# SSM front phase: ada-modulation row scaling and u block stores moved from GpSimd to ScalarE, with the opening loads and sums of the scan phase reordered

A Trainium2 kernel in raw Bass, reviewed for correctness before it was run.

## The reference

~~~python
import math
import jax, jax.numpy as jnp
from jax import lax
import numpy as np
D_MODEL = 1024
BATCH = 1
SEQ = 4096
DEPTH = 2
N_MIXERS = 2
N_SSM_LAYERS = (DEPTH + 1) // 2
N_CONV_LAYERS = DEPTH // 2
SSM_WIDTH = D_MODEL
SSM_GROUP = 16
SSM_GROUPS = SSM_WIDTH // SSM_GROUP
SSM_STATE = 64
SSM_CHUNK = 128
DT_MIN = 0.001
DT_MAX = 0.1
CONV_WIDTH = D_MODEL
CONV_K = 3
N_GROUPS = 4
EXPERTS_PER_GROUP = 8
N_EXPERTS = N_GROUPS * EXPERTS_PER_GROUP
TOP_K = 2
D_EXPERT = D_MODEL // 2
RMS_EPS = 1e-6
kernel_name = 'hybrid_s5_shortconv_hier_moe'
def rmsnorm(x, g):
    x32 = x.astype(jnp.float32)
    y = x32 * lax.rsqrt(jnp.mean(x32 * x32, axis=-1, keepdims=True) + RMS_EPS)
    return (y * g.astype(jnp.float32)).astype(x.dtype)
def modulate(h, shift, scale):
    return h * (1 + scale[:, None, :]) + shift[:, None, :]
def _complex_affine_combine(e1, e2):
    a1r, a1i, b1r, b1i = e1
    a2r, a2i, b2r, b2i = e2
    return (a2r * a1r - a2i * a1i,
            a2r * a1i + a2i * a1r,
            a2r * b1r - a2i * b1i + b2r,
            a2r * b1i + a2i * b1r + b2i)
def s5_mixer(h, w_in, lam_re, lam_im, log_dt, b_re, b_im, c_re, c_im, d_skip, w_glu):
    f32 = jnp.float32
    bsz, seq, _ = h.shape
    u = (h @ w_in).astype(f32)
    lr, li = lam_re.astype(f32), lam_im.astype(f32)
    dt = jnp.exp(log_dt.astype(f32))[:, None]
    mag = jnp.exp(lr * dt)
    ab_re = mag * jnp.cos(li * dt)
    ab_im = mag * jnp.sin(li * dt)
    den = lr * lr + li * li
    cf_re = ((ab_re - 1) * lr + ab_im * li) / den
    cf_im = (ab_im * lr - (ab_re - 1) * li) / den
    br, bi = b_re.astype(f32), b_im.astype(f32)
    bb_re = cf_re[..., None] * br - cf_im[..., None] * bi
    bb_im = cf_re[..., None] * bi + cf_im[..., None] * br
    cr, ci = c_re.astype(f32), c_im.astype(f32)
    n_chunks = seq // SSM_CHUNK
    uc = u.reshape(bsz, n_chunks, SSM_CHUNK, SSM_GROUPS, SSM_GROUP).transpose(1, 0, 2, 3, 4)
    blk_shape = (bsz, SSM_CHUNK, SSM_GROUPS, SSM_STATE)
    a_re = jnp.broadcast_to(ab_re, blk_shape)
    a_im = jnp.broadcast_to(ab_im, blk_shape)
    def chunk_step(carry, u_blk):
        h_re, h_im = carry
        bu_re = jnp.einsum('btgk,gpk->btgp', u_blk, bb_re)
        bu_im = jnp.einsum('btgk,gpk->btgp', u_blk, bb_im)
        A_re, A_im, S_re, S_im = lax.associative_scan(
            _complex_affine_combine, (a_re, a_im, bu_re, bu_im), axis=1)
        st_re = S_re + A_re * h_re[:, None] - A_im * h_im[:, None]
        st_im = S_im + A_re * h_im[:, None] + A_im * h_re[:, None]
        y = (jnp.einsum('btgp,gkp->btgk', st_re, cr)
             - jnp.einsum('btgp,gkp->btgk', st_im, ci))
        return (st_re[:, -1], st_im[:, -1]), y
    h0 = jnp.zeros((bsz, SSM_GROUPS, SSM_STATE), f32)
    _, ys = lax.scan(chunk_step, (h0, h0), uc)
    y = ys.transpose(1, 0, 2, 3, 4).reshape(bsz, seq, SSM_WIDTH) + d_skip.astype(f32) * u
    y = jax.nn.gelu(y).astype(h.dtype)
    val, gate = jnp.split(y @ w_glu, 2, axis=-1)
    return val * jax.nn.sigmoid(gate)
def short_conv_mixer(h, w_in, conv_w, w_out):
    b_g, c_g, v = jnp.split(h @ w_in, 3, axis=-1)
    u = c_g * v
    z = lax.conv_general_dilated(
        u, conv_w[:, None, :].astype(u.dtype), window_strides=(1,),
        padding=[(CONV_K - 1, 0)], dimension_numbers=('NWC', 'WIO', 'NWC'),
        feature_group_count=CONV_WIDTH)
    return (b_g * z) @ w_out
def hier_moe(h, wg, bg, we, be, w1, w3, w2):
    f32 = jnp.float32
    bsz, seq, d = h.shape
    T = bsz * seq
    hf = h.reshape(T, d)
    g_prob = jax.nn.softmax((hf @ wg).astype(f32) + bg.astype(f32), axis=-1)
    gp, gi = lax.top_k(g_prob, 1)
    e_logits = ((hf @ we).astype(f32) + be.astype(f32)).reshape(T, N_GROUPS, EXPERTS_PER_GROUP)
    e_sel = jnp.take_along_axis(e_logits, gi[:, :, None], axis=1)[:, 0]
    ev, ei = lax.top_k(e_sel, TOP_K)
    wts = gp * jax.nn.softmax(ev, axis=-1)
    eid = gi * EXPERTS_PER_GROUP + ei
    flat_e = eid.reshape(-1)
    order = jnp.argsort(flat_e)
    tok = order // TOP_K
    sizes = jnp.bincount(flat_e, length=N_EXPERTS).astype(jnp.int32)
    xs = hf[tok]
    a = lax.ragged_dot(xs, w1, sizes)
    b = lax.ragged_dot(xs, w3, sizes)
    o = lax.ragged_dot(jax.nn.silu(a) * b, w2, sizes)
    o = o * wts.reshape(-1)[order][:, None].astype(o.dtype)
    y = jnp.zeros_like(hf).at[tok].add(o)
    return y.reshape(bsz, seq, d)
def setup_inputs(seed: int = 0) -> dict:
    f32 = jnp.float32
    key = jax.random.key(seed)
    ks = jax.random.split(key, 32)
    def nrm(k, shape, scale):
        return jax.random.normal(k, shape, f32) * scale
    n_idx = jnp.arange(SSM_STATE, dtype=f32)
    ssm_shape = (N_SSM_LAYERS, SSM_GROUPS, SSM_STATE)
    return {
        'x': nrm(ks[0], (BATCH, SEQ, D_MODEL), 1.0),
        'c': nrm(ks[1], (BATCH, D_MODEL), 1.0),
        'ada_w': nrm(ks[2], (DEPTH, D_MODEL, 6 * D_MODEL), 0.1 * D_MODEL ** -0.5),
        'ada_b': nrm(ks[3], (DEPTH, 6 * D_MODEL), 0.02),
        'norm1_g': 1.0 + nrm(ks[4], (DEPTH, D_MODEL), 0.02),
        'norm2_g': 1.0 + nrm(ks[5], (DEPTH, D_MODEL), 0.02),
        'ssm_w_in': nrm(ks[6], (N_SSM_LAYERS, D_MODEL, SSM_WIDTH), D_MODEL ** -0.5),
        'ssm_lam_re': -0.5 + nrm(ks[7], ssm_shape, 0.01),
        'ssm_lam_im': math.pi * n_idx + nrm(ks[8], ssm_shape, 0.01),
        'ssm_log_dt': jax.random.uniform(ks[9], (N_SSM_LAYERS, SSM_GROUPS), f32,
                                         math.log(DT_MIN), math.log(DT_MAX)),
        'ssm_b_re': nrm(ks[10], (N_SSM_LAYERS, SSM_GROUPS, SSM_STATE, SSM_GROUP), (2 * SSM_GROUP) ** -0.5),
        'ssm_b_im': nrm(ks[11], (N_SSM_LAYERS, SSM_GROUPS, SSM_STATE, SSM_GROUP), (2 * SSM_GROUP) ** -0.5),
        'ssm_c_re': nrm(ks[12], (N_SSM_LAYERS, SSM_GROUPS, SSM_GROUP, SSM_STATE), SSM_STATE ** -0.5),
        'ssm_c_im': nrm(ks[13], (N_SSM_LAYERS, SSM_GROUPS, SSM_GROUP, SSM_STATE), SSM_STATE ** -0.5),
        'ssm_d': nrm(ks[14], (N_SSM_LAYERS, SSM_WIDTH), 1.0),
        'ssm_w_glu': nrm(ks[15], (N_SSM_LAYERS, SSM_WIDTH, 2 * D_MODEL), SSM_WIDTH ** -0.5),
        'conv_w_in': nrm(ks[16], (N_CONV_LAYERS, D_MODEL, 3 * CONV_WIDTH), D_MODEL ** -0.5),
        'conv_w': nrm(ks[17], (N_CONV_LAYERS, CONV_K, CONV_WIDTH), CONV_K ** -0.5),
        'conv_w_out': nrm(ks[18], (N_CONV_LAYERS, CONV_WIDTH, D_MODEL), CONV_WIDTH ** -0.5),
        'moe_wg': nrm(ks[19], (DEPTH, D_MODEL, N_GROUPS), D_MODEL ** -0.5),
        'moe_bg': nrm(ks[20], (DEPTH, N_GROUPS), 0.01),
        'moe_we': nrm(ks[21], (DEPTH, D_MODEL, N_EXPERTS), D_MODEL ** -0.5),
        'moe_be': nrm(ks[22], (DEPTH, N_EXPERTS), 0.01),
        'moe_w1': nrm(ks[23], (DEPTH, N_EXPERTS, D_MODEL, D_EXPERT), D_MODEL ** -0.5),
        'moe_w3': nrm(ks[24], (DEPTH, N_EXPERTS, D_MODEL, D_EXPERT), D_MODEL ** -0.5),
        'moe_w2': nrm(ks[25], (DEPTH, N_EXPERTS, D_EXPERT, D_MODEL), D_EXPERT ** -0.5),
        'final_g': 1.0 + nrm(ks[26], (D_MODEL,), 0.02),
    }
def reference(x, c, ada_w, ada_b, norm1_g, norm2_g,
              ssm_w_in, ssm_lam_re, ssm_lam_im, ssm_log_dt, ssm_b_re, ssm_b_im,
              ssm_c_re, ssm_c_im, ssm_d, ssm_w_glu,
              conv_w_in, conv_w, conv_w_out,
              moe_wg, moe_bg, moe_we, moe_be, moe_w1, moe_w3, moe_w2, final_g):
    cond = jax.nn.silu(c)
    for i in range(DEPTH):
        mod = cond @ ada_w[i] + ada_b[i]
        sh1, sc1, g1, sh2, sc2, g2 = jnp.split(mod, 6, axis=-1)
        hn = modulate(rmsnorm(x, norm1_g[i]), sh1, sc1)
        j = i // N_MIXERS
        if i % N_MIXERS == 0:
            out = s5_mixer(hn, ssm_w_in[j], ssm_lam_re[j], ssm_lam_im[j], ssm_log_dt[j],
                           ssm_b_re[j], ssm_b_im[j], ssm_c_re[j], ssm_c_im[j],
                           ssm_d[j], ssm_w_glu[j])
        else:
            out = short_conv_mixer(hn, conv_w_in[j], conv_w[j], conv_w_out[j])
        x = x + (1 + g1)[:, None, :] * out
        hn = modulate(rmsnorm(x, norm2_g[i]), sh2, sc2)
        x = x + (1 + g2)[:, None, :] * hier_moe(hn, moe_wg[i], moe_bg[i], moe_we[i], moe_be[i],
                                                moe_w1[i], moe_w3[i], moe_w2[i])
    return rmsnorm(x, final_g)
_drawn_inputs = setup_inputs
def setup_inputs(seed=0):
    import zlib
    import numpy as np
    out = dict(_drawn_inputs(seed))
    spreads = {}
    factors = {}
    for name, (base, spread) in spreads.items():
        noise = np.random.default_rng([zlib.crc32(name.encode()), seed]).standard_normal(out[name].shape)
        drawn = base * np.exp(spread * noise) if base else spread * noise
        out[name] = __import__('jax').numpy.asarray(drawn.astype(out[name].dtype))
    for name, factor in factors.items():
        out[name] = (out[name] * factor).astype(out[name].dtype)
    return out
~~~

## The kernel before

This version passed the check below.

Parts that the change does not touch are left out, as marked.

~~~python
from contextlib import ExitStack
import numpy as np
import concourse.bass as bass
from concourse import mybir
F32 = mybir.dt.float32
F32R = mybir.dt.float32r
I32 = mybir.dt.int32
ALU = mybir.AluOpType
ACT = mybir.ActivationFunctionType
AX = mybir.AxisListType
P = 128
D = 1024
KD = D // P
T = 4096
NT = T // P
HALF = 512
L = T // P
G, S, CH = 64, 64, 16
KB = L * CH // P
SB = L // KB
BG = 4
NB = G // BG
NG, EG, NE = 4, 8, 32
FE = 512
KF = FE // P
TILES = 2 * T // P + NE - 1
SLOTS = (TILES + 1) * P
EPS = 1e-6
LINE = 512
MOD = 6 * D
# ... lines 31 to 38 left out
def at(i, s, d=0, slots=2):
    return i + (s + d) // slots, (s + d) % slots
def pairs(eng, n, body):
    body(0, True, False)
    with eng.Fori(1, n - 1) as i:
        body(i, False, False)
    body(n - 1, False, True)
def each(n, body):
    for i in range(n):
        body(i, i == 0, i == n - 1)
class Core:
    def __init__(self, nc, ctx):
        self.nc, self.ctx = nc, ctx
    def sem(self, name, n=None):
        if n is None:
            return self.nc.alloc_semaphore(name)
        return [self.nc.alloc_semaphore(f"{name}{i}") for i in range(n)]
# ... lines 56 to 58 left out
    def line_up(self, ctx, name, shape):
        if 4 * int(np.prod(shape[1:])) >= 2048:
            gap = -(-(-self.nc.sbuf_base // 32) * 32) % LINE
            if gap:
                ctx.enter_context(self.nc.sbuf_tensor(name + "_gap", [P, gap // 4], F32))
    def sb(self, ctx, name, shape, dt=F32):
        self.line_up(ctx, name, shape)
        return ctx.enter_context(self.nc.sbuf_tensor(name, shape, dt))
# ... lines 67 to 77 left out
    def ps(self, ctx, name, shape):
        return ctx.enter_context(self.nc.psum_tensor(name, shape, F32))
# ... lines 80 to 104 left out
class PartialSums:
    SLOTS = 3
    def __init__(self, core, ctx, tag, cond, w, b, out):
        self.cond, self.b, self.out = cond, b, out
        self.w = w.rearrange("(k p) (q n) -> q k p n", p=P, n=HALF)
# ... lines 110 to 113 left out
        self.acc, self.zero = core.sb(ctx, f"{tag}_ada_sum", [P, HALF]), core.sb(ctx, f"{tag}_ada_bias_row", [P, HALF])
    def load(self, pool, n):
        s = n % self.SLOTS
        pool.dma_start(self.buf[s][:], self.w[n // KD][n % KD]).then_inc(self.ld[s], 16)
    def load_bias(self, pool, q):
        pool.dma_start(self.zero[0:1, :], self.b[:, q * HALF:(q + 1) * HALF]).then_inc(self.bias, 16)
    def clear(self, pool):
        pool.memset(self.zero[:], 0.0).then_inc(self.step, 1)
        pool.wait_ge(self.step, 1)
    def start(self, pool):
        self.load_bias(pool, 0)
        for n in range(self.SLOTS):
            self.load(pool, n)
    def run(self, pool, first, end):
        for n in range(first * KD, end * KD):
            q, k, s = n // KD, n % KD, n % self.SLOTS
            pool.wait_ge(self.ld[s], 16 * (n // self.SLOTS) + 16)
            if k == 0:
                pool.wait_ge(self.bias, 16 * q + 16)
                if q >= 1:
                    pool.wait_ge(self.st, 16 * q)
            pool.tensor_scalar(self.buf[s][:], self.buf[s][:], self.cond[:, 1, k:k + 1], None, ALU.mult).then_inc(self.step, 1)
            pool.wait_ge(self.step, 2 * n + 2)
            pool.tensor_tensor(self.acc[:], self.buf[s][:], self.zero[:] if k == 0 else self.acc[:], ALU.add) \
                .then_inc(self.step, 1)
            pool.wait_ge(self.step, 2 * n + 3)
            if n + self.SLOTS < self.chunks * KD:
                self.load(pool, n + self.SLOTS)
            if k == 0 and q + 1 < self.chunks:
                self.load_bias(pool, q + 1)
            if k == KD - 1:
                pool.dma_start(self.out[q], self.acc[:]).then_inc(self.st, 16)
    def finish(self, pool):
        pool.wait_ge(self.st, 16 * self.chunks)
def load_mod(sp, mod_dram, layer, which, dst, sem):
    sp.dma_start(dst, row(mod_dram[layer:layer + 1, :], which * D, D)).then_inc(sem, 16)
def fold_scale(dve, chain, gain, scale):
    chain(dve.scalar_tensor_tensor(out=gain, in0=scale, scalar=1.0, in1=gain, op0=ALU.add, op1=ALU.mult))
def ssm_front(core, ident, x, norm_g, w_in, lam_re, lam_im, log_dt, b_re, b_im, c_re, c_im, d_skip, tab, u_stage, u_halves, u_dram, rot_dram, cond,
              c_in, ada_w, ada_b, partial):
    nc = core.nc
    TWO_PI = 2 * np.pi
    C1 = 6.28125
    C2 = float(np.float32(TWO_PI - C1))
    BLK, QUARTERS, LANES = 4, 4, 32
    FINE, COARSE = 8, L * 4 // 8
    x_view = x.rearrange("b (c t) d -> t c (b d)", t=L)
    u_view = u_dram.rearrange("g c (n f) -> n c g f", f=BLK * CH)
    ada_view = ada_w[0].rearrange("(k p) n -> k p n", p=P)
    CHUNKS = (0, 1, 2, 3, 5, 6, 7, 8, 8)
    t_ld, rows_ld, x_half, y_half = (core.sem(f"t_{n}_loaded") for n in ("lam", "rows", "b", "b_swapped"))
    t_step, rows_ready, lam_tp, lam_out = (core.sem(f"t_{n}") for n in ("dve_step", "rows_ready", "lam_turned", "lam_out"))
    c_tp, to_act, to_dve, t_done = (core.sem(f"t_{n}") for n in ("c_turned", "for_act", "from_act", "coefficients"))
    sw, skip_ld, p_step = core.sem("t_clear_step"), core.sem("t_skip_loaded"), core.sem("t_power_step")
    powers, turns = core.sem("t_powers"), core.sem("t_turns")
    rot_step, rot_ready, rot_st = core.sem("t_rot_step"), core.sem("t_rot_ready"), core.sem("t_rot_stored", 2)
    c_ld, b_ld, cond_ready = core.sem("mod_c_loaded"), core.sem("mod_b_loaded"), core.sem("mod_cond")
    m_ld, m_row, m_row_out, m_mm = core.sem("mod_w_loaded", KD), core.sem("mod_row"), core.sem("mod_row_out"), core.sem("mod_spread")
    gain_ld, shift_out = core.sem("a_gain_loaded"), core.sem("a_shift_out")
    w_ld, x_ld = core.sem("a_w_loaded", KD), core.sem("a_x_loaded", 2)
    w_hi_ready, w_ready = core.sem("a_w_hi_ready"), core.sem("a_w_split")
    step, var, std = core.sem("a_dve_step"), core.sem("a_var_ready", 2), core.sem("a_std_ready", 2)
    hn_ready = core.sem("a_hn_ready", 2)
    tp, thi, tlo = core.sem("a_transposed", 2), core.sem("a_hT_hi", 2), core.sem("a_hT_lo", 2)
    mm, ev = core.sem("a_product", 2), core.sem("a_evacuated", 2)
    blk_ready, blk_stored = core.sem("a_block_ready"), core.sem("a_block_stored", 2)
    stage_free, ones_set = core.sem("a_stage_free"), core.sem("a_ones_set")
    with ExitStack() as ctx:
        gain = core.sb(ctx, "a_gain", [P, D])
        shift, shift_at = core.sb_at(ctx, "a_shift", [P, D])
        w_raw, w_lo = core.raw_low(ctx, "a_w", [P, KD, D])
        w_hi, w_hi_at = core.sb_at(ctx, "a_w_hi", [P, KD, D], F32R)
        xb = core.sbs(ctx, "a_x", 2, [P, D])
        hn, hn_at = zip(*(core.sb_at(ctx, f"a_hn{s}", [P, D]) for s in range(2)))
        stat = core.sbs(ctx, "a_stat", 2, [P, 4])
        h_hi, h_hi_at = zip(*(core.sb_at(ctx, f"a_hT_hi{s}", [P, KD, P], F32R) for s in range(2)))
        h_lo, h_lo_at = zip(*(core.sb_at(ctx, f"a_hT_lo{s}", [P, KD, P], F32R) for s in range(2)))
        stage, stage_at = u_stage
        core.line_up(ctx, "a_ada_first", [P, D])
# ... lines 193 to 203 left out
        X, Y = (nc.alloc_sbuf_tensor_at(f"t_b{n}", [P, G, CH], F32, offset=o) for n, o in zip("xy", h_lo_at))
# ... lines 205 to 216 left out
        T_LOADS = 16 * 5
# ... lines 218 to 220 left out
        ROT_FIRST = 4
# ... lines 222 to 229 left out
        def _(sp):
            for h in range(2):
                hs = slice(h * S, h * S + S)
                sp.dma_start(X[hs], (b_re, b_im)[h][0].rearrange("g p c -> p g c")).then_inc(x_half, 16)
            for h in range(2):
                sp.dma_start(lam[0:S, h, :], lam_re[0]).then_inc(t_ld, 16)
# ... lines 236 to 243 left out
            for q in range(KD):
                sp.dma_start(piece(w_raw, q), piece(w_in[0].rearrange("(k p) n -> p k n", p=P), q)).then_inc(w_ld[q], 16)
            def load(i, s):
                sp.wait_ge(hn_ready[s], i)
                sp.dma_start(xb[s][:], x_view[2 * i + s]).then_inc(x_ld[s], 16)
# ... lines 249 to 252 left out
            load(1, 0)
            load(1, 1)
            for i in range(NT // 2):
                for s in range(2):
                    if i + 2 < NT // 2:
                        load(i + 2, s)
                    rot_store(i, s)
            for h in range(2):
                sp.wait_ge(rot_st[h], 16 * NB)
        @block.gpsimd
        def _(pool):
            c = Chain(pool, sw)
            pool.sem_inc(stage_free, 2)
            pool.memset(ones[:], 1.0).then_inc(ones_set, 1)
            c(pool.memset(tab.skip[:], 0.0))
            pool.dma_start(gain[:], row(norm_g[0:1, :], 0, D)).then_inc(gain_ld, 16)
            for i in range(4):
                pool.dma_start(tab.skip[32 * i:32 * i + CH, :], d_skip[0].rearrange("(b i c) -> i c b", i=4, c=CH)[i],
                               allow_slow_non_contiguous=True).then_inc(skip_ld, 16)
            pool.wait_ge(skip_ld, 16 * 4)
            pool.wait_ge(t_done, 1)
            pool.wait_ge(m_mm, QUARTERS)
            c = Chain(pool, p_step)
            tt, ts = pool.tensor_tensor, pool.tensor_scalar
            def unit():
# ... lines 278 to 318 left out
                dr, di = tab.pr[:, :, m + 1:2 * m + 1], tab.pi[:, :, m + 1:2 * m + 1]
                a, b = q1[:, :, 0:m], q2[:, :, 0:m]
                c(tt(dr, sr, mr, ALU.mult))
                c(tt(a, si, mi, ALU.mult))
                c(tt(di, sr, mi, ALU.mult))
                c(tt(b, si, mr, ALU.mult))
                c(tt(dr, dr, a, ALU.subtract))
                c(tt(di, di, b, ALU.add))
                m *= 2
            pool.sem_inc(powers, 1)
            later.clear(pool)
            later.start(pool)
            LAST = NT // BLK - 1
            for n in range(LAST):
                pool.wait_ge(blk_ready, BLK * n + BLK)
                pool.dma_start(u_view[n ^ 1], stage[:, n % 2, :, :]).then_inc(blk_stored[n % 2], 16)
                later.run(pool, CHUNKS[n], CHUNKS[n] + (CHUNKS[n + 1] > CHUNKS[n]))
                pool.wait_ge(blk_stored[n % 2], 16 * (n // 2) + 16)
                pool.sem_inc(stage_free, 1)
                later.run(pool, CHUNKS[n] + 1, CHUNKS[n + 1])
            later.finish(pool)
            for h in range(2):
                hs = slice(h * G // 2, (h + 1) * G // 2)
                pool.wait_ge(ev[1], NT + h + 1)
                pool.dma_start(u_view[LAST ^ 1][:, hs, :], stage[:, LAST % 2, hs, :]).then_inc(u_halves[h], 16)
        @block.vector
        def _(dve):
            c = Chain(dve, t_step)
            tt, ts, stt = dve.tensor_tensor, dve.tensor_scalar, dve.scalar_tensor_tensor
            c(dve.memset(sg[0:S, :], -1.0))
            c(dve.memset(sg[S:P, :], 1.0))
            dve.wait_ge(rows_ld, 32)
            for h in range(2):
                c(ts(crow[:, 1, :, h, :], crow[:, 0, :, 1 - h, :], -1.0, None, ALU.mult))
            c(ts(crow[:, 0, :, 1, :], crow[:, 0, :, 1, :], -1.0, None, ALU.mult))
            dve.sem_inc(rows_ready, 1)
            dve.wait_ge(lam_tp, 1)
# ... lines 356 to 410 left out
            def sum_of_squares(c, i, s):
# ... lines 412 to 415 left out
                dve.tensor_scalar(stat[s][:, 1:2], stat[s][:, 0:1], 1.0 / D, EPS, ALU.mult, ALU.add) \
                   .then_inc(var[s], 1)
            def scaled(c, i, s):
                dve.wait_ge(std[s], i + 1)
                c(dve.reciprocal(stat[s][:, 3:4], stat[s][:, 2:3]))
# ... lines 421 to 474 left out
            for k in range(KD):
                dve.wait_ge(w_hi_ready, k + 1)
                dve.tensor_tensor(piece(w_lo, k), piece(w_raw, k), piece(w_hi, k).bitcast(F32), ALU.subtract) \
                   .then_inc(w_ready, 1)
            def body(i, first, last):
                for s in range(2):
                    if not (last and s == 1):
# ... lines 482 to 488 left out
        def _(pe):
# ... lines 490 to 501 left out
            pe.wait_ge(cond_ready, 1)
            pe.wait_ge(ones_set, 1)
            pe.wait_ge(b_ld, 16)
            lanes = lambda q: slice(q * LANES, (q + 1) * LANES)
# ... lines 506 to 524 left out
            def products(i, s):
                pe.wait_ge(tlo[s], i + 2)
                pe.wait_ge(ev[s], 2 * i + 2)
                for n in range(2):
                    for k in range(KD):
                        if isinstance(i, int) and i + s == 0 and k % 2 == 0:
                            pe.wait_ge(w_ready, 4 * n + k // 2 + 1)
                        last = product(pe, pU[s][:, n, :], (h_hi[s][:, k, :], h_lo[s][:, k, :]),
                                       (w_hi[:, k, bass.ts(n, HALF)], w_lo[:, k, bass.ts(n, HALF)]),
                                       k == 0, k == KD - 1)
                    last.then_inc(mm[s], 1)
            transposes(0, 0)
            def body(i, first, last):
                for s in range(2):
                    if not (last and s == 1):
# ... lines 540 to 543 left out
        def _(act):
            act.dma_start(cond[:, 0, :], c_in.rearrange("b (k p) -> p (b k)", p=P), allow_slow_non_contiguous=True) \
               .then_inc(c_ld, 16)
            act.dma_start(bias[:], ada_b[0:1, 0:2 * D]).then_inc(b_ld, 16)
            for s in range(2):
                act.sem_inc(tlo[s], 1)
                act.sem_inc(ev[s], 2)
            act.wait_ge(c_ld, 16)
            act.activation(cond[:, 1, :], cond[:, 0, :], ACT.Silu).then_inc(cond_ready, 1)
            act.wait_ge(x_half, 32)
            for h in range(2):
# ... lines 555 to 560 left out
            act.activation(ab[:, 4, :], ab[:, 3, :], ACT.Sin)
            act.activation(ab[:, 5, :], ab[:, 3, :], ACT.Sin, scale=0.5).then_inc(to_dve, 1)
            def std_of(i, s):
                act.wait_ge(var[s], i + 1)
                act.activation(stat[s][:, 2:3], stat[s][:, 1:2], ACT.Sqrt).then_inc(std[s], 1)
            def high(i, s):
                act.wait_ge(tp[s], i + 2)
                act.wait_ge(mm[s], 2 * i + 2)
                for h in range(2):
                    act.activation(h_hi[s][:, 4 * h:4 * h + 4, :], pT[s][:, 4 * h:4 * h + 4, :], ACT.Copy) \
                       .then_inc(thi[s], 1)
            def evacuate(i, s):
                t = 2 * i + s
                act.wait_ge(stage_free, t // BLK + 1)
                for n in range(2):
                    act.wait_ge(mm[s], 2 * i + n + 3)
                    act.activation(stage_v[:, bass.ds(t // BLK % 2, 1), n * 32:n * 32 + 32, bass.ds(BLK - 1 - t % BLK, 1), :].squeeze(3).squeeze(1),
                                   pU[s][:, n, :].rearrange("p (g f) -> p g f", f=CH), ACT.Copy) \
                       .then_inc(ev[s], 1)
                act.wait_ge(ev[s], 2 * i + 4)
                act.sem_inc(blk_ready, 1)
            def split(q):
                act.wait_ge(w_ld[q], 16)
                act.activation(piece(w_hi, q), piece(w_raw, q), ACT.Copy).then_inc(w_hi_ready, 1)
            std_of(0, 0)
            act.wait_ge(m_row, 1)
            act.activation(later.zero[:], ps_row, ACT.Copy).then_inc(m_row_out, 1)
            std_of(0, 1)
            act.wait_ge(t_done, 1)
            act.wait_ge(m_mm, QUARTERS)
            act.activation(shift[:], shift_ps, ACT.Copy).then_inc(shift_out, 1)
            split(0)
            split(1)
            high(0, 0)
            for q in range(2, KD):
                split(q)
            def body(i, first, last):
                for s in range(2):
                    if not (last and s == 1):
                        high(*at(i, s, 1))
                    if not last:
                        std_of(*at(i, s, 2))
                    evacuate(i, s)
            pairs(act, NT // 2, body)
def ssm_scan(core, ident, tab, u_stage, u_halves, u_dram, rot_dram, y_dram, k_dram, partial, mod_dram):
    nc = core.nc
    LANES, PAD = 32, (SB - 1) * CH
    y_view = y_dram.rearrange("(c t) (n f) -> n c t f", t=L, f=2 * BG * CH)
    u_ld, zeroed = core.sem("s_u_loaded", BG), core.sem("s_zeroed")
    p_term, o_term = core.sem("s_p_pool_term"), core.sem("s_o_pool_term")
    p_half, o_half = core.sem("s_p_first_term"), core.sem("s_o_first_term")
    p_ready, o_ready = core.sem("s_p_table"), core.sem("s_o_table")
    ut_psum, ut_out = core.sem("s_uT_in_psum"), core.sem("s_uT_out")
    p_psum, p_out = core.sem("s_p_in_psum"), core.sem("s_p_out")
    k_psum, k_out, b_ready = core.sem("s_k_in_psum"), core.sem("s_k_out"), core.sem("s_b_ready")
    k_st, r_ld, pad_st = core.sem("s_k_stored", 2), core.sem("s_r_loaded", 2), core.sem("s_pad_stored", 2)
# ... lines 617 to 622 left out
    FIRST, SUMS = 2 * D, (MOD - 2 * D) // P
    start, diag_set = core.sem("s_dve_start"), core.sem("s_diag_set")
    with ExitStack() as ctx:
# ... lines 626 to 633 left out
        O = [core.sbs(ctx, f"s_o{b}_", BG, [P, L + 1, CH]) for b in range(2)]
        R = [core.sbs(ctx, f"s_r{b}_", BG, [P, L, CH]) for b in range(2)]
# ... lines 636 to 651 left out
        def _(sp):
            def load(i, s):
                for g in range(BG):
                    n = number(i, s, g)
                    sp.wait_ge(ut_psum, n + 1)
                    sp.dma_start(flat(us[g][:]), u_dram[bass.ds(n, 1)].squeeze(0)).then_inc(u_ld[g], 16)
            def load_rot(i, s):
                b = 2 * i + s
                sp.wait_ge(before, b + 1)
                sp.dma_start(rot[s][:].rearrange("p h g c -> p (h g c)"),
                             rot_dram[bass.ds(b, 1)].squeeze(0).rearrange("p h n -> p (h n)")).then_inc(rot_ld[s], 16)
            def toeplitz(i, s):
                b = 2 * i + s
                sp.wait_ge(k_out, b + 1)
                sp.dma_start(k_dram[s][:, PAD:], ks[s][:]).then_inc(k_st[s], 16)
                sp.wait_ge(k_st[s], 16 * i + 16)
                for g in range(BG):
                    moved = bass.AP(tensor=k_dram.tensor, offset=(s * P + g * LANES) * (PAD + L * CH),
                                    ap=[[CH, SB], [PAD + L * CH, CH], [1, L * CH]])
                    sp.dma_start(flat(R[s][g][:]), moved).then_inc(r_ld[s], 16)
            sp.wait_ge(zeroed, BG + 2)
            for s in range(2):
                sp.dma_start(k_dram[s][:, 0:PAD], pad[:]).then_inc(pad_st[s], 16)
            load_rot(0, 0)
            sp.wait_ge(u_halves[0], 16)
            load(0, 0)
            sp.dma_start(part[:].rearrange("p (q n) -> p q n", n=HALF), partial[0:SUMS * P // HALF].rearrange("q p n -> p q n")) \
              .then_inc(sum_ld, 16)
            load_rot(0, 1)
            for s in range(2):
                sp.wait_ge(pad_st[s], 16)
            toeplitz(0, 0)
            sp.wait_ge(u_halves[1], 16)
            load(0, 1)
            def body(i, first, last):
                for s in range(2):
                    if not last:
                        load(i + 1, s)
                        load_rot(i + 1, s)
                    if not (last and s == 1):
                        toeplitz(*at(i, s, 1))
            pairs(sp, NB // 2, body)
        @block.gpsimd
        def _(pool):
# ... lines 696 to 714 left out
            pool.memset(diag[:], 0.0).then_inc(zeroed, 1)
            pool.memset(ones[:], 1.0).then_inc(ones_set, 1)
            term_o(0, 0)
            term_p(0, 0)
            term_p(0, 1)
            def body(i, first, last):
                for s in range(2):
                    if not (last and s == 1):
# ... lines 723 to 727 left out
        def _(dve):
# ... lines 729 to 731 left out
            dve.sem_inc(w_ready, 2)
            def table_p(i, s, gs):
                for g in gs:
                    n = number(i, s, g)
# ... lines 736 to 739 left out
                for g in gs:
# ... lines 741 to 743 left out
                    dve.tensor_tensor(pt[g][:], pt[g][:], t2p[g][:], ALU.add).then_inc(p_ready, 1)
            def table_o(i, s, gs):
                for g in gs:
                    n = number(i, s, g)
# ... lines 748 to 806 left out
            prepare(0, 0, True, True)
            def body(i, first, last):
                for s in range(2):
                    if not (last and s == 1):
# ... lines 811 to 813 left out
        def _(act):
# ... lines 815 to 817 left out
            def prepare(i, s, g):
                n = number(i, s, g)
                act.wait_ge(ut_psum, n + BG + 1)
                act.activation(uT[s][g][:], pU[:], ACT.Copy).then_inc(ut_out, 1)
                act.wait_ge(p_psum, n + BG + 1)
                act.activation(pw[g % 2][:], pP[:], ACT.Copy).then_inc(p_out, 1)
            def feed(i, s, g):
                n = number(i, s, g)
# ... lines 826 to 828 left out
            def swap_v(i, s):
# ... lines 830 to 832 left out
                for h in range(2):
                    act.activation(vs[h * S:h * S + S], pV[s][S - h * S:P - h * S], ACT.Copy).then_inc(v_swapped, 1)
            def swap_g(i, s):
                b = 2 * i + s
                act.wait_ge(g_ready, BG * b + BG)
                act.wait_ge(before, b + 2)
                for h in range(2):
                    act.activation(gs_[h * S:h * S + S], g_[S - h * S:P - h * S], ACT.Copy).then_inc(g_swapped, 1)
            def gelu(i, s, g):
                if s == 0 and g == 0 and i >= 2:
                    act.wait_ge(y_st[i % 2], 16 * (i // 2))
                act.wait_ge(y_psum, number(i, s, g) + 2 * BG + 1)
                q = (s * BG + g) * CH
                act.activation(stage[i % 2][:, :, q:q + CH], pY[g % 2][:], ACT.Gelu_apprx_tanh).then_inc(y_out, 1)
            def store(i, lo, hi):
                act.wait_ge(y_out, 2 * BG * i + hi + 2)
                cols = slice(lo * CH, hi * CH)
                act.dma_start(y_view[i][:, :, cols], stage[i % 2][:, :, cols]).then_inc(y_st[i % 2], 16)
            def sum_copy():
                act.wait_ge(sum_psum, 1)
                act.activation(sums[:], pS[:, 0:SUMS], ACT.Copy).then_inc(sum_out, 1)
            def sum_store():
                act.wait_ge(sumT_psum, 1)
                act.activation(sumsT[:], pS[0:SUMS, SUMS:], ACT.Copy).then_inc(sumT_out, 1)
                act.wait_ge(sumT_out, 1)
                act.dma_start(mod_dram[0:1, FIRST:].rearrange("a (q n) -> (a q) n", n=P), sumsT[:]).then_inc(sum_st, 16)
            act.wait_ge(zeroed, BG + 2)
            for g in range(BG):
                lanes = slice(g * LANES, g * LANES + CH)
                act.activation(diag[lanes, :], ident[lanes, lanes], ACT.Copy).then_inc(diag_set, 1)
            for g in range(BG):
                feed(0, 0, g)
# ... lines 865 to 869 left out
            END = NB // 2 - 1
            def body(i, first, last):
                for s in range(2):
                    more = not (last and s == 1)
# ... lines 874 to 904 left out
        def _(pe):
# ... lines 906 to 955 left out
            def carry(i, s, g):
                if g == 0:
                    pe.wait_ge(before, 2 * i + s + 3)
                pe.matmul(flat(pY[g % 2][:]), sx[s][:, g, :], flat(O[s][g][:])[:, CH:], start=False, stop=True,
                          skip_group_check=True).then_inc(y_psum, 1)
            def part_sums():
                pe.wait_ge(sum_ld, 16)
                pe.wait_ge(ones_set, 1)
                for n in range(SUMS):
                    last = pe.matmul(pS[:, n:n + 1], part[:, n * P:(n + 1) * P], ones[:], start=True, stop=True)
                last.then_inc(sum_psum, 1)
            def part_turned():
                pe.wait_ge(sum_out, 1)
                pe.transpose(pS[0:SUMS, SUMS:], sums[:], ident[:]).then_inc(sumT_psum, 1)
            response(0, 0)
            states(0, 0)
            part_sums()
            def body(i, first, last):
                for s in range(2):
                    more = not (last and s == 1)
                    ii, ss = at(i, s, 1)
                    if more:
                        states(ii, ss)
                        response(ii, ss)
                    if first and s == 0:
                        part_turned()
                    for g in range(BG):
                        inside(i, s, g)
                        carry(i, s, g)
# ... lines 985 to 991 left out
NL = NG + NE
class Routes:
    B = 4
# ... lines 995 to 1001 left out
def project(core, ident, tag, layer, glu, src, w, x_view, norm_g, wg, bg, we, be, mod_dram, x1_dram, hn_dram, routes,
# ... lines 1003 to 1005 left out
    NB_ = (4 if glu else 2)
# ... lines 1007 to 1014 left out
    BT = routes.B
    r_set, r_step, r_mask, r_psum, r_out = (sem(f"route_{n}") for n in ("set", "step", "mask", "in_psum", "read"))
    pad_st = sem("pad_stored") if later is not None else None
    with ExitStack() as ctx:
# ... lines 1019 to 1048 left out
        OH = [room.take(f"oh{k}", [P, BT, NE]) for k in range(2)]
# ... lines 1050 to 1057 left out
        KQ = NB_
# ... lines 1059 to 1111 left out
        def _(pool):
# ... lines 1113 to 1121 left out
            if later is not None:
                sums.clear(pool)
                for h in range(2):
                    pool.dma_start(x1_dram[T:T + P, h * HALF:(h + 1) * HALF], sums.zero[:]).then_inc(pad_st, 16)
                pool.wait_ge(pad_st, 32)
                sums.start(pool)
# ... lines 1128 to 1130 left out
        def _(dve):
# ... lines 1132 to 1136 left out
            def finish(i, s):
                n = 2 * i + s
                c = Chain(dve, step, base + (6 if glu else 5) * n)
                dve.wait_ge(mm, NB_ * n + NB_)
                dve.wait_ge(x_ld[s], 16 * i + 16)
                if glu:
# ... lines 1143 to 1175 left out
            def choose(b):
# ... lines 1177 to 1201 left out
                dve.sem_inc(r_mask, 1)
            def place(b):
                c, tt, red = chosen, dve.tensor_tensor, dve.tensor_reduce
                now = slice(b * BT, b * BT + BT)
# ... lines 1206 to 1227 left out
            c(dve.tensor_scalar(gate1[:], gate1[:], 1.0, None, ALU.add))
            def body(i, first, last):
                for s in range(2):
                    if not (last and s == 1):
# ... lines 1232 to 1246 left out
        def _(act):
# ... lines 1248 to 1250 left out
            def high(i, s):
# ... lines 1252 to 1255 left out
                if not (isinstance(i, int) and i == 0):
                    act.wait_ge(mm, NB_ * (2 * i + s) - NB_)
                raw = pT if glu else srcb[s]
                for h in range(2):
                    act.activation(h_hi[s][:, 4 * h:4 * h + 4, :], raw[:, 4 * h:4 * h + 4, :], ACT.Copy) \
                       .then_inc(thi[s], 1)
            def gate(i, s):
                n = 2 * i + s
                act.wait_ge(var, n + 1)
                for h in range(2):
                    act.wait_ge(mm, NB_ * n + h + 1)
                    act.activation(acc[:, h, :], pM[s][:, 2 + h, :], ACT.Sigmoid).then_inc(gated, 1)
                    if h == 0 and n >= 2:
                        out_lT(*at(i, s, -2))
# ... lines 1270 to 1273 left out
            def out_lT(i, s):
                act.wait_ge(lt_psum, 2 * i + s + 1)
                act.activation(lT[0:64 + NL, :], pH[0:64 + NL, 1, :], ACT.Copy).then_inc(lt_out, 1)
            def out_h(i, s):
                n = 2 * i + s
                act.wait_ge(ht_psum, n + 2)
                act.activation(hT[:], pH[:], ACT.Copy).then_inc(ht_out, 1)
            if glu:
                act.sem_inc(var, 1)
# ... lines 1283 to 1286 left out
            for q in range(KD if glu else 0):
                act.wait_ge(w_ld[q], 16)
                act.activation(piece(w_hi, q), piece(w_raw, q), ACT.Copy).then_inc(w_hi_ready, 1)
            def body(i, first, last):
                for s in range(2):
                    if not (last and s == 1):
# ... lines 1293 to 1305 left out
        def _(pe):
# ... lines 1307 to 1314 left out
            def products(i, s, between=None):
# ... lines 1316 to 1327 left out
                for place, b in enumerate(order):
                    if glu and b == 0:
                        pe.wait_ge(out_read, n + 1)
                    for k in range(KD):
# ... lines 1332 to 1335 left out
                        if glu and isinstance(i, int) and i + s == 0 and k % KQ == 0:
                            pe.wait_ge(w_split, (place * KD + k) // KQ + 1)
                        last = product(pe, pM[s][:, b, :], (h_hi[s][:, k, :], h_lo[s][:, k, :]),
                                       (w_hi[:, k, bass.ts(b, HALF)], w_lo[:, k, bass.ts(b, HALF)]),
                                       k == 0, k == KD - 1)
                    last.then_inc(mm, 1)
            def turned_hn(i, s):
                n = 2 * i + s
# ... lines 1344 to 1369 left out
            if glu:
                turned(0, 0)
            def body(i, first, last):
                for s in range(2):
                    if glu and not (last and s == 1):
# ... lines 1375 to 1385 left out
def moe(core, ident, tag, layer, routes, table, w1, w3, w2, mod_dram, hn_dram, x1_dram, partial=None, next_w=None):
# ... lines 1387 to 1389 left out
    ZS = TILES + 3
# ... lines 1391 to 1407 left out
    with ExitStack() as ctx:
# ... lines 1409 to 1426 left out
        OH = [room.take(f"oh{k}", [P, NT, NE]) for k in range(2)]
# ... lines 1428 to 1431 left out
        B = [room.take(f"hot_lane{s}", [P, GRP, P]) for s in range(2)]
        E = [room.take(f"hot_col{s}", [P, GRP, ZS]) for s in range(2)]
        A = [room.take(f"hot_values{s}", [P, GRP, 2 * ZS]) for s in range(2)]
# ... lines 1435 to 1454 left out
        def _(sp):
# ... lines 1456 to 1463 left out
            if partial is not None:
                sp.dma_start(part[:], partial.rearrange("q p n -> p q n")).then_inc(p_ld, 16)
            sp.dma_start(flat(gate2[:]), row(mod_dram[layer:layer + 1, :], G2 * D, D)).then_inc(gate_ld, 16)
            load_w2(0, 0)
# ... lines 1468 to 1491 left out
        def _(pool):
# ... lines 1493 to 1501 left out
            def gather(t, prior):
                pool.wait_ge(xt_psum, prior) if prior is not None else pool.wait_ge(slots_ready, 1)
                pool.tensor_copy(gx[:], gidx[:, bass.ds(t, 1)]).then_inc(gi_ready, 1)
                pool.wait_ge(gi_ready, t + 1)
                pool.sem_inc(gath, 1)
# ... lines 1507 to 1509 left out
            def scatter(t):
                pool.wait_ge(o_out, 2 * t + 4)
                pool.tensor_copy(sx[:], sidx[:, bass.ds(t, 1)]).then_inc(si_ready, 1)
                pool.wait_ge(si_ready, t + 1)
                pool.sem_inc(scat, 1)
# ... lines 1515 to 1527 left out
        def _(pe):
# ... lines 1529 to 1538 left out
            if partial is not None:
                pe.wait_ge(p_ld, 16)
                pe.wait_ge(setup, 6)
                for q in range(PARTS):
                    if q >= 2:
                        pe.wait_ge(p_out, q - 1)
                    pe.matmul((pA, pB)[q % 2][0:1, :], one[:], part[:, q, :], start=True, stop=True).then_inc(p_mm, 1)
            def turn_x(t):
                pe.wait_ge(x_ld, 16 * t + 16)
# ... lines 1548 to 1620 left out
        def _(act):
            def w13_high(e, s, round_, q):
                m, k = q // W13Q, 2 * (q % W13Q)
                act.wait_ge(w13_ld[s][m][k // 4], 16 * round_ + 16)
                act.activation(W13[s][2][:, m, k:k + 2, :], W13[s][0][:, m, k:k + 2, :], ACT.Copy).then_inc(w13_hi, 1)
            def w2_split(e, t, n):
                act.wait_ge(w2_ld[n], 16 * e + 16)
                act.wait_ge(o_psum, 2 * t + n + 1)
                for k in (0, 2):
                    act.activation(w2_high[:, n, k:k + 2, :], w2_raw[:, n, k:k + 2, :], ACT.Copy).then_inc(w2_hi, 1)
            def x_high(t, q, first=False):
                act.wait_ge(xt_psum, t + 1)
                if not first:
                    act.wait_ge(b_mm, 2 * t + q - 1)
                act.activation(xT_hi[:, 4 * q:4 * q + 4, :], pX[:, 4 * q:4 * q + 4, :], ACT.Copy).then_inc(xt_hi, 1)
            def h_high(t):
                for q in range(2):
# ... lines 1638 to 1672 left out
            if partial is not None:
                for q in range(PARTS):
                    act.wait_ge(p_mm, q + 1)
                    if q >= ROWS:
                        act.wait_ge(p_st[q % ROWS], 16 * (q // ROWS))
                    act.activation(prow[:, q % ROWS, :], (pA, pB)[q % 2][0:1, :], ACT.Copy).then_inc(p_out, 1)
                    act.wait_ge(p_out, q + 1)
                    act.dma_start(mod_dram[layer + 1:layer + 2, q * HALF:(q + 1) * HALF], prow[:, q % ROWS, :]).then_inc(p_st[q % ROWS], 16)
# ... lines 1681 to 1703 left out
            if next_w is not None:
                for k in range(KD):
                    act.wait_ge(n_ld[k], 16)
                    act.activation(n_hi[:, k, :, :], n_raw[:, k, :, :], ACT.Copy).then_inc(n_high, 1)
        @block.vector
        def _(dve):
# ... lines 1710 to 1872 left out
def final_norm(core, tag, x_dram, gain_src, out):
    nc = core.nc
    W = 8
# ... lines 1876 to 1931 left out
def conv_in(core, ident, tag, x_dram, norm_g, mod_row, w_in, conv_w, hT_dram, z_dram, w_next, n_raw, n_lo, n_hi, next_at, first_w, n_src):
    nc = core.nc
    NC_, MC = 4, 2
    W = P * MC
    TB, TPB = T // HALF, HALF // P
    GROUPS = 3 * MC
# ... lines 1938 to 2248 left out
def program(nc, x, c, ada_w, ada_b, norm1_g, norm2_g, ssm_w_in, ssm_lam_re, ssm_lam_im, ssm_log_dt, ssm_b_re,
            ssm_b_im, ssm_c_re, ssm_c_im, ssm_d, ssm_w_glu, conv_w_in, conv_w, conv_w_out, moe_wg, moe_bg, moe_we,
            moe_be, moe_w1, moe_w3, moe_w2, final_g, out):
    dram = lambda name, shape, dt=F32: nc.dram_tensor(name, shape, dt).ap()
# ... lines 2253 to 2291 left out
_INS = ["x", "c", "ada_w", "ada_b", "norm1_g", "norm2_g", "ssm_w_in", "ssm_lam_re", "ssm_lam_im", "ssm_log_dt",
        "ssm_b_re", "ssm_b_im", "ssm_c_re", "ssm_c_im", "ssm_d", "ssm_w_glu", "conv_w_in", "conv_w", "conv_w_out",
        "moe_wg", "moe_bg", "moe_we", "moe_be", "moe_w1", "moe_w3", "moe_w2", "final_g"]
_OUTS = [((1, T, D), "float32")]
def kernel(**inputs):
# ... lines 2297 to 2302 left out
    for name in _INS:
        a = _np.ascontiguousarray(inputs[name])
        arrays[f"in_{name}_dram"] = a
        args.append(nc.dram_tensor(f"in_{name}_dram", a.shape, _mybir.dt.from_np(a.dtype), kind="ExternalInput").ap())
    for i, (shape, dtype) in enumerate(_OUTS):
        dt = _mybir.dt.from_np(_np.dtype(dtype))
        args.append(nc.dram_tensor(f"out_{i}_dram", shape, dt, kind="ExternalOutput").ap())
# ... lines 2310 to 2313 left out
~~~

## The change

The ada partial sums needed two GpSimd passes per weight row, a scale and an add, interleaved with block stores that GpSimd also issued. The scale becomes a ScalarE activation with a per-partition scale, spread over 21 of the 32 tiles, so GpSimd only adds and reloads. ScalarE, which already evacuates the blocks, issues their stores itself, so two handshake semaphores disappear and its tile loop is unrolled. In the scan phase, the partial-sum load, the second rotation load and the column sums move ahead of the wait for u.

~~~diff
--- before.py
+++ after.py
@@ -142,8 +142,28 @@
             if k == 0 and q + 1 < self.chunks:
                 self.load_bias(pool, q + 1)
             if k == KD - 1:
                 pool.dma_start(self.out[q], self.acc[:]).then_inc(self.st, 16)
+    def scaled(self, act, n, done):
+        s = n % self.SLOTS
+        act.wait_ge(self.ld[s], 16 * (n // self.SLOTS) + 16)
+        act.activation(self.buf[s][:], self.buf[s][:], ACT.Copy, scale=self.cond[:, 1, n % KD:n % KD + 1]).then_inc(done, 1)
+    def added(self, pool, n, done):
+        q, k, s = n // KD, n % KD, n % self.SLOTS
+        pool.wait_ge(done, n + 1)
+        if k == 0:
+            pool.wait_ge(self.bias, 16 * q + 16)
+            if q >= 1:
+                pool.wait_ge(self.st, 16 * q)
+        pool.tensor_tensor(self.acc[:], self.buf[s][:], self.zero[:] if k == 0 else self.acc[:], ALU.add) \
+            .then_inc(self.step, 1)
+        pool.wait_ge(self.step, n + 2)
+        if n + self.SLOTS < self.chunks * KD:
+            self.load(pool, n + self.SLOTS)
+        if k == 0 and q + 1 < self.chunks:
+            self.load_bias(pool, q + 1)
+        if k == KD - 1:
+            pool.dma_start(self.out[q], self.acc[:]).then_inc(self.st, 16)
     def finish(self, pool):
         pool.wait_ge(self.st, 16 * self.chunks)
 def load_mod(sp, mod_dram, layer, which, dst, sem):
     sp.dma_start(dst, row(mod_dram[layer:layer + 1, :], which * D, D)).then_inc(sem, 16)
@@ -159,9 +179,9 @@
     FINE, COARSE = 8, L * 4 // 8
     x_view = x.rearrange("b (c t) d -> t c (b d)", t=L)
     u_view = u_dram.rearrange("g c (n f) -> n c g f", f=BLK * CH)
     ada_view = ada_w[0].rearrange("(k p) n -> k p n", p=P)
-    CHUNKS = (0, 1, 2, 3, 5, 6, 7, 8, 8)
+    SUMS_FROM, SUMS_OVER, LAST = 9, 21, NT // BLK - 1
     t_ld, rows_ld, x_half, y_half = (core.sem(f"t_{n}_loaded") for n in ("lam", "rows", "b", "b_swapped"))
     t_step, rows_ready, lam_tp, lam_out = (core.sem(f"t_{n}") for n in ("dve_step", "rows_ready", "lam_turned", "lam_out"))
     c_tp, to_act, to_dve, t_done = (core.sem(f"t_{n}") for n in ("c_turned", "for_act", "from_act", "coefficients"))
     sw, skip_ld, p_step = core.sem("t_clear_step"), core.sem("t_skip_loaded"), core.sem("t_power_step")
@@ -175,10 +195,10 @@
     step, var, std = core.sem("a_dve_step"), core.sem("a_var_ready", 2), core.sem("a_std_ready", 2)
     hn_ready = core.sem("a_hn_ready", 2)
     tp, thi, tlo = core.sem("a_transposed", 2), core.sem("a_hT_hi", 2), core.sem("a_hT_lo", 2)
     mm, ev = core.sem("a_product", 2), core.sem("a_evacuated", 2)
-    blk_ready, blk_stored = core.sem("a_block_ready"), core.sem("a_block_stored", 2)
-    stage_free, ones_set = core.sem("a_stage_free"), core.sem("a_ones_set")
+    blk_stored = core.sem("a_block_stored", 2)
+    ada_scaled, ones_set = core.sem("a_ada_scaled"), core.sem("a_ones_set")
     with ExitStack() as ctx:
         gain = core.sb(ctx, "a_gain", [P, D])
         shift, shift_at = core.sb_at(ctx, "a_shift", [P, D])
         w_raw, w_lo = core.raw_low(ctx, "a_w", [P, KD, D])
@@ -261,9 +281,8 @@
                 sp.wait_ge(rot_st[h], 16 * NB)
         @block.gpsimd
         def _(pool):
             c = Chain(pool, sw)
-            pool.sem_inc(stage_free, 2)
             pool.memset(ones[:], 1.0).then_inc(ones_set, 1)
             c(pool.memset(tab.skip[:], 0.0))
             pool.dma_start(gain[:], row(norm_g[0:1, :], 0, D)).then_inc(gain_ld, 16)
             for i in range(4):
@@ -327,21 +346,11 @@
                 m *= 2
             pool.sem_inc(powers, 1)
             later.clear(pool)
             later.start(pool)
-            LAST = NT // BLK - 1
-            for n in range(LAST):
-                pool.wait_ge(blk_ready, BLK * n + BLK)
-                pool.dma_start(u_view[n ^ 1], stage[:, n % 2, :, :]).then_inc(blk_stored[n % 2], 16)
-                later.run(pool, CHUNKS[n], CHUNKS[n] + (CHUNKS[n + 1] > CHUNKS[n]))
-                pool.wait_ge(blk_stored[n % 2], 16 * (n // 2) + 16)
-                pool.sem_inc(stage_free, 1)
-                later.run(pool, CHUNKS[n] + 1, CHUNKS[n + 1])
+            for n in range(later.chunks * KD):
+                later.added(pool, n, ada_scaled)
             later.finish(pool)
-            for h in range(2):
-                hs = slice(h * G // 2, (h + 1) * G // 2)
-                pool.wait_ge(ev[1], NT + h + 1)
-                pool.dma_start(u_view[LAST ^ 1][:, hs, :], stage[:, LAST % 2, hs, :]).then_inc(u_halves[h], 16)
         @block.vector
         def _(dve):
             c = Chain(dve, t_step)
             tt, ts, stt = dve.tensor_tensor, dve.tensor_scalar, dve.scalar_tensor_tensor
@@ -570,16 +579,27 @@
                     act.activation(h_hi[s][:, 4 * h:4 * h + 4, :], pT[s][:, 4 * h:4 * h + 4, :], ACT.Copy) \
                        .then_inc(thi[s], 1)
             def evacuate(i, s):
                 t = 2 * i + s
-                act.wait_ge(stage_free, t // BLK + 1)
-                for n in range(2):
-                    act.wait_ge(mm[s], 2 * i + n + 3)
-                    act.activation(stage_v[:, bass.ds(t // BLK % 2, 1), n * 32:n * 32 + 32, bass.ds(BLK - 1 - t % BLK, 1), :].squeeze(3).squeeze(1),
-                                   pU[s][:, n, :].rearrange("p (g f) -> p g f", f=CH), ACT.Copy) \
+                n, place = t // BLK, BLK - 1 - t % BLK
+                if t % BLK == 0 and n >= 2:
+                    act.wait_ge(blk_stored[n % 2], 16 * (n // 2))
+                for h in range(2):
+                    act.wait_ge(mm[s], 2 * i + h + 3)
+                    gs = slice(h * G // 2, (h + 1) * G // 2)
+                    act.activation(stage_v[:, n % 2, gs, place, :], pU[s][:, h, :].rearrange("p (g f) -> p g f", f=CH), ACT.Copy) \
                        .then_inc(ev[s], 1)
-                act.wait_ge(ev[s], 2 * i + 4)
-                act.sem_inc(blk_ready, 1)
+                    if t % BLK == BLK - 1 and n == LAST:
+                        act.wait_ge(ev[s], 2 * i + h + 3)
+                        act.dma_start(u_view[n ^ 1][:, gs, :], stage[:, n % 2, gs, :]).then_inc(u_halves[h], 16)
+                    if h == 0 and 0 <= t - SUMS_FROM < SUMS_OVER:
+                        chunks = later.chunks * KD
+                        for k in range(chunks * (t - SUMS_FROM) // SUMS_OVER, chunks * (t - SUMS_FROM + 1) // SUMS_OVER):
+                            later.scaled(act, k, ada_scaled)
+                if t % BLK == BLK - 1 and n < LAST:
+                    act.wait_ge(ev[0], 2 * i + 4)
+                    act.wait_ge(ev[1], 2 * i + 4)
+                    act.dma_start(u_view[n ^ 1], stage[:, n % 2, :, :]).then_inc(blk_stored[n % 2], 16)
             def split(q):
                 act.wait_ge(w_ld[q], 16)
                 act.activation(piece(w_hi, q), piece(w_raw, q), ACT.Copy).then_inc(w_hi_ready, 1)
             std_of(0, 0)
@@ -600,9 +620,11 @@
                         high(*at(i, s, 1))
                     if not last:
                         std_of(*at(i, s, 2))
                     evacuate(i, s)
-            pairs(act, NT // 2, body)
+            each(NT // 2, body)
+            for k in range(2):
+                act.wait_ge(blk_stored[k], 16 * ((LAST + 1 - k) // 2))
 def ssm_scan(core, ident, tab, u_stage, u_halves, u_dram, rot_dram, y_dram, k_dram, partial, mod_dram):
     nc = core.nc
     LANES, PAD = 32, (SB - 1) * CH
     y_view = y_dram.rearrange("(c t) (n f) -> n c t f", t=L, f=2 * BG * CH)
@@ -668,17 +690,17 @@
                 for g in range(BG):
                     moved = bass.AP(tensor=k_dram.tensor, offset=(s * P + g * LANES) * (PAD + L * CH),
                                     ap=[[CH, SB], [PAD + L * CH, CH], [1, L * CH]])
                     sp.dma_start(flat(R[s][g][:]), moved).then_inc(r_ld[s], 16)
+            sp.dma_start(part[:].rearrange("p (q n) -> p q n", n=HALF), partial[0:SUMS * P // HALF].rearrange("q p n -> p q n")) \
+              .then_inc(sum_ld, 16)
             sp.wait_ge(zeroed, BG + 2)
             for s in range(2):
                 sp.dma_start(k_dram[s][:, 0:PAD], pad[:]).then_inc(pad_st[s], 16)
             load_rot(0, 0)
+            load_rot(0, 1)
             sp.wait_ge(u_halves[0], 16)
             load(0, 0)
-            sp.dma_start(part[:].rearrange("p (q n) -> p q n", n=HALF), partial[0:SUMS * P // HALF].rearrange("q p n -> p q n")) \
-              .then_inc(sum_ld, 16)
-            load_rot(0, 1)
             for s in range(2):
                 sp.wait_ge(pad_st[s], 16)
             toeplitz(0, 0)
             sp.wait_ge(u_halves[1], 16)
@@ -966,11 +988,11 @@
                 last.then_inc(sum_psum, 1)
             def part_turned():
                 pe.wait_ge(sum_out, 1)
                 pe.transpose(pS[0:SUMS, SUMS:], sums[:], ident[:]).then_inc(sumT_psum, 1)
+            part_sums()
             response(0, 0)
             states(0, 0)
-            part_sums()
             def body(i, first, last):
                 for s in range(2):
                     more = not (last and s == 1)
                     ii, ss = at(i, s, 1)
~~~

## The check

The check is the build for the chip, then a run in the instruction-level simulator with its race detector on. The run must end, and the outputs must be finite and agree with the reference within bounds. The ways it can end:

A. it passes
B. a data race: two accesses to the same memory (SBUF, PSUM or DRAM) that nothing orders, a PSUM bank conflict among them
C. a semaphore race: a wait that different increments can meet, or an increment or clear that is not ordered with a wait and can change what the wait sees
D. deadlock or hang: instructions wait on each other for ever, whether the build finds the cycle, the simulator stops, or the run times out
E. NaN or inf turns up in an output or on the way
F. wrong values: finite, but they differ from the reference by more than the check allows
G. a read of memory that was never written or still holds another tile's data, or an access out of bounds
H. the build refuses the kernel: no space, an operand or instruction that the hardware rules do not allow, or a check of the builder such as low-precision accumulation
I. the chip stops the program with an error

## The review, before the run

**Row buffers `buf[s]` (three slots).**
- The DMA fills a slot, and ScalarE waits `ld[s] >= 16 * (n // 3) + 16`, scales in place and increments `ada_scaled`.
- GpSimd waits `done >= n + 1`, adds, waits `step >= n + 2`, and only then loads row n+3.
- `clear` leaves `step` at 1 and each add gives one, so row n reaches exactly n+2.
- At n = 63 the slot is 0 and the wait is 352, which is 22 loads of 16.
- One load per slot is in flight.

**Coverage of the rows.** `chunks` is 8 (the old `CHUNKS` ended there), so there are 64 rows. The range `64*(t-9)//21` to `64*(t-8)//21` for t = 9..29 starts at 0, ends at 64 and has no gaps. GpSimd adds 64.

**`acc`, `zero` and `cond`.**
- The `st >= 16 * q` wait still guards `acc`.
- The next bias load is issued after the k = 0 add has completed.
- ScalarE wrote `cond[:, 1, :]` itself, so the scale read is a same-engine read after write. It is closed by `pe.wait_ge(cond_ready, 1)` followed by `act.wait_ge(m_mm, QUARTERS)`.

**Deadlock in the front phase.** From t = 9 ScalarE waits for GpSimd loads. GpSimd's loop now waits only on `ada_scaled`, its own adds and its own DMAs. Before the change, ScalarE already needed GpSimd past its powers at t = 8 through `stage_free`, so this adds no new cycle.

**`stage` slots.**
- Block n is stored at t = 4n+3 after `ev[0]` and `ev[1]` reach 2i+4. Each starts at 2 and gains 2 per trip, so the counts are exact.
- Reuse at t = 4n waits `blk_stored[n % 2] >= 16 * (n // 2)`: 16, 16, 32, 32, 48, 48 for n = 2..7. These are exactly the same-slot predecessors, so no two stores share a semaphore in flight.

**Last block.** Each half waits `ev[1] >= 33 + h`, matching the old `NT + h + 1`. Tile 30 counts on `ev[0]`, which is not waited for here. Tile 31 follows it on ScalarE, and the Trainium skill's PSUM page describes that queue as strict FIFO with increments on completion. The passing version already relied on this: the Sin into `ab[:, 4, :]` has no increment and is covered by the next one's `to_dve`. The first half's DMA and the second half's activation touch disjoint groups.

**Stores of neighbouring blocks now overlap.** They write interleaved 256-byte runs of `u_dram`, with disjoint bytes. The scan's y stores already use similarly strided column slices.

**Hand-over to the scan; least trusted.** Formerly GpSimd waited for every block and for the sums before issuing the `u_halves` stores, so that semaphore covered everything. Now block 6 and `partial` are covered by `act.wait_ge(blk_stored[k], ...)` (64 and 48), by `later.finish(pool)`, and by engines meeting at the end of the block. The code elsewhere relies on the same meeting, as in the opening loads of `moe` from `partial` and `mod_dram`. A remaining worry is `part` or `rot[1]` overlaying `u_stage`. Slot 0 is covered by the 64 wait. Only an overlay on the last block would be newly exposed, and the omitted allocations cannot rule that out.

**`load_rot(0, 1)` moved up.** It waits `before >= 2`. `carry` for block 0 needs 3 and `swap_g` for block 0 needs 2, so the starting value should be 2. The load then does not depend on u.

**`part_sums` first on TensorE.** It needs only `sum_ld`, now SP's first DMA, and `ones_set`, an early GpSimd memset. `states(0, 1)` already ran between `part_sums` and `part_turned`, so `pS` should not share a bank with the state tiles.

**Operands.** The Trainium skill's ScalarE activation page allows a per-partition pointer scale. `stage_v[:, n % 2, gs, place, :]` is [128, 32, 16], matching the rearranged `pU`. The product stays fp32. A store has 8192 runs, 512 per engine, far under the queue limit.

Chances: A 82, B 7, C 2, D 3, E 0.5, F 2, G 1, H 2, I 0.5.

Forecast: A

## The result

The version passed the check. It also gave the right result on a Trainium2 chip.

## An earlier try

An earlier version of this change failed with a semaphore race:

~~~text
SemaphoreRace: Pool (I-2673) clears semaphore 168:a_block_stored0 from 64 to 0 but is not ordered after these increments of it, which may then land after it:
  Activation (I-2604) (incremented it to 64)
~~~

From that version to this one:

~~~diff
--- before.py
+++ after.py
@@ -616,18 +616,20 @@
                 split(q)
             def body(i, first, last):
                 for s in range(2):
                     if not (last and s == 1):
                         high(*at(i, s, 1))
                     if not last:
                         std_of(*at(i, s, 2))
                     evacuate(i, s)
             each(NT // 2, body)
+            for k in range(2):
+                act.wait_ge(blk_stored[k], 16 * ((LAST + 1 - k) // 2))
 def ssm_scan(core, ident, tab, u_stage, u_halves, u_dram, rot_dram, y_dram, k_dram, partial, mod_dram):
     nc = core.nc
     LANES, PAD = 32, (SB - 1) * CH
     y_view = y_dram.rearrange("(c t) (n f) -> n c t f", t=L, f=2 * BG * CH)
     u_ld, zeroed = core.sem("s_u_loaded", BG), core.sem("s_zeroed")
     p_term, o_term = core.sem("s_p_pool_term"), core.sem("s_o_pool_term")
     p_half, o_half = core.sem("s_p_first_term"), core.sem("s_o_first_term")
     p_ready, o_ready = core.sem("s_p_table"), core.sem("s_o_table")
     ut_psum, ut_out = core.sem("s_uT_in_psum"), core.sem("s_uT_out")
~~~

## Why

**What decides it: the two closing waits.** The earlier try had the same change without `act.wait_ge(blk_stored[k], 16 * ((LAST + 1 - k) // 2))`. It failed because GpSimd cleared `a_block_stored0` at 64 without being ordered after ScalarE's increment to 64.

The counts give exactly that number. `LAST` is 7, so blocks 0 to 6 store through `blk_stored` and block 7 through `u_halves`.
- Slot 0 takes blocks 0, 2, 4 and 6 and ends at 64. The waits for its reuse, at n = 2, 4 and 6, ask for 16, 32 and 48, so nothing waited for 64.
- Slot 1 takes blocks 1, 3 and 5 and ends at 48. The wait at n = 7 already asks for 48.

So only slot 0 was exposed, by the store of block 6, issued at t = 27. The added loop waits for 64 and 48, and the second value repeats the n = 7 wait.

In the version before, GpSimd waited for every such store itself: `pool.wait_ge(blk_stored[n % 2], 16 * (n // 2) + 16)`. Moving the stores to ScalarE dropped that wait for the last store of slot 0.

A wait on ScalarE satisfied the complaint about GpSimd's clear. ScalarE's end of phase must therefore be ordered before that clear, though the line that does so is not printed.

**Block 6 as data.** Of the stores to `u_dram`, the scan's printed loads wait by name for `u_halves` alone. The Trainium skill's page "DMA: Bandwidth & Descriptors" says completion is not first-in first-out per issuing engine. The 64 wait, with the meeting of the engines, covers block 6 as data too. Whether the earlier try would also have raced on `u_dram` is not run; the printed message names only the semaphore.

**Row buffers.** ScalarE scales row n after its load. GpSimd adds after `pool.wait_ge(done, n + 1)`, and row n+3 is loaded only after `pool.wait_ge(self.step, n + 2)`. `clear` leaves `step` at 1 and there is one add per row, so the count is exact. Keeping the old `2 * n + 3` would ask for 3 at n = 0, where only 2 increments can have come, and GpSimd would stop (not run).

**No cycle.** In ScalarE's order, `scaled` of row n-3 stands before `scaled` of row n. The latter waits for a load that GpSimd issues after adding row n-3, and that add waits for the earlier `scaled`. The remaining waits in `added` are for GpSimd's own adds and DMAs. The ranges over t = 9 to 29 give rows 0 to 63 once each. A range ending short would leave GpSimd waiting on `ada_scaled` (not run).

**Stage slots.** At t = 4n ScalarE waits for the previous store from that slot before overwriting it. The middle stores wait for both `ev` counters. The last halves wait only for `ev[1]` at 33 and 34, as the passing version did.

**Scan reorder.** The load of `partial` used to stand behind `u_halves[0]`, which GpSimd raised after `later.finish(pool)`. It now rests on `finish` and the end of the phase. Without `finish`, the last sum store would lack its explicit wait (not run).

The pass does not show how much margin each order has, nor whether the change is faster.

## On a chip

Here the chip run is reported and gave the right result. It does not show how often it was repeated or whether the kernel became faster; nothing shown settles either.

## The review in hindsight

The forecast was right. The deciding step was counting the closing waits, "(64 and 48)", together with `later.finish(pool)` and the meeting of the engines at the end of the phase. The hand-over was also named as the least trusted place, and that is where the earlier try failed.

One real gap remains. The review explains those waits only as cover for block 6 as data and for `stage` slot 0. It never says that a semaphore is cleared after the phase and that the clear must be ordered after every DMA increment. The earlier try shows that this is what the checker demanded, as a semaphore race. Comparing the in-loop waits for slot 0, which stop at 48, with its total of 64 would have shown why the loop is needed. The same count for slot 1 would have shown that its closing wait repeats the one at n = 7.

## What to carry to other kernels

When DMA issues move to another engine, list the final value of each completion semaphore and find the wait that asks for that value. Waits that guard reuse of a buffer stop one use short, so the last store of a slot may have no waiter. An increment that nobody waits for can race with a later clear of the semaphore even if every in-loop count is exact.
